# A change to a kernel

A Trainium2 kernel in raw Bass. Each change is traced through the code before it is run; then its result is given, and at the end why.

## The inputs

From the reference program:

~~~python
D_MODEL = 1024
BATCH = 1
SEQ = 2048
DEPTH = 2
DEC_BATCH = 8
DEC_SEQ = 1
PAST_LEN = 4096
PAGE_SIZE = 128
HEAD_DIM = 64
GROUP_W = D_MODEL // 4
CONV_W = GROUP_W
CONV_K = 3
RWKV_W = GROUP_W
RWKV_HEADS = RWKV_W // HEAD_DIM
LORA_W = 64
LORA_A = 64
RWKV_SHIFT_W = 3 * RWKV_W + LORA_W + LORA_A
MLA_HEADS = GROUP_W // HEAD_DIM
Q_RANK = 256
KV_RANK = 128
NOPE_DIM = 64
ROPE_DIM = 32
V_DIM = HEAD_DIM
MLA_W = MLA_HEADS * V_DIM
N_MEM = 256
MEM_HEADS = 4
MEM_W = MEM_HEADS * HEAD_DIM
D_MIX = CONV_W + RWKV_W + MLA_W + MEM_W
IN_SPLITS = (CONV_W, CONV_W, CONV_W, CONV_W, RWKV_SHIFT_W, RWKV_W, Q_RANK, KV_RANK, ROPE_DIM, MLA_W, MEM_W, MEM_W)
D_IN = 4 * CONV_W + RWKV_SHIFT_W + RWKV_W + Q_RANK + KV_RANK + ROPE_DIM + MLA_W + 2 * MEM_W
RWKV_SPLITS = (RWKV_W, RWKV_W, RWKV_W, LORA_W, LORA_A)
Q_BLOCK = 128
RMS_EPS = 1e-6
LNX_EPS = 64e-5
ROPE_BASE = 10000.0
DECAY_SCALE = 0.6065306597
MLA_SCALE = (NOPE_DIM + ROPE_DIM) ** -0.5
NEG_INF = -1e30
~~~

The reference program's inputs, by name, type and shape:

~~~text
x_prompt: float32 [1, 2048, 1024]
x_sample: float32 [8, 1, 1024]
cache_ckv: float32 [2, 320, 128, 128]
cache_krope: float32 [2, 320, 128, 32]
cache_mem_k: float32 [2, 8, 256, 4, 64]
cache_mem_v: float32 [2, 8, 256, 4, 64]
state_conv: float32 [2, 8, 2, 256]
state_rwkv_shift: float32 [2, 8, 896]
state_rwkv: float32 [2, 8, 4, 64, 64]
page_table: int32 [8, 32]
mem_prompt: float32 [1, 256, 1024]
pre_norm_g: float32 [2, 1024]
post_norm_g: float32 [2, 1024]
w_in: float32 [2, 1024, 3360]
w_out: float32 [2, 1024, 1024]
conv_w: float32 [2, 3, 256]
rwkv_mu: float32 [2, 896]
rwkv_w0: float32 [2, 256]
rwkv_w2: float32 [2, 64, 256]
rwkv_a0: float32 [2, 256]
rwkv_a2: float32 [2, 64, 256]
rwkv_k_k: float32 [2, 256]
rwkv_k_a: float32 [2, 256]
rwkv_r_k: float32 [2, 4, 64]
rwkv_lnx_g: float32 [2, 256]
rwkv_lnx_b: float32 [2, 256]
mla_q_norm_g: float32 [2, 256]
mla_w_uq: float32 [2, 256, 384]
mla_kv_norm_g: float32 [2, 128]
mla_w_uk: float32 [2, 128, 4, 64]
mla_w_uv: float32 [2, 128, 4, 64]
mem_norm_g: float32 [2, 1024]
w_mem_k: float32 [2, 1024, 256]
w_mem_v: float32 [2, 1024, 256]
~~~

## The kernel

This version passes the check below. Parts that the changes do not touch are left out, as marked.

~~~python
from contextlib import ExitStack
import concourse.bass as bass
import numpy as np
from concourse import mybir
F32 = mybir.dt.float32
BF16 = mybir.dt.bfloat16
I32 = mybir.dt.int32
ALU = mybir.AluOpType
ACT = mybir.ActivationFunctionType
AX = mybir.AxisListType.X
MULT, ADD, SUB, POW, MAX, MIN = ALU.mult, ALU.add, ALU.subtract, ALU.pow, ALU.max, ALU.min
P = 128
D = 1024
KD = D // P
L = 2
S = 2048
NS = 8
T = 256
NB = S // T
# ... lines 20 to 33 left out
STEPS = sum((b // 2 + 1) * 8 for b in range(NB))
GROUPS = [("wlal", 1792, 128), ("k", 1280, 256), ("r", 1024, 256), ("v", 1536, 256), ("ckv", 2432, 192),
          ("qd", 2176, 256), ("mq", 2848, 256), ("cx", 512, 256), ("cc", 256, 256), ("cb", 0, 256),
          ("cg", 768, 256), ("rg", 1920, 256), ("ag", 2592, 256), ("mg", 3104, 256)]
NG = len(GROUPS)
TILES = [(g, i, 128 * i, min(128, w - 128 * i)) for g, (_, _, w) in enumerate(GROUPS) for i in range((w + 127) // 128)]
NTILES = len(TILES)
BY_ACT = {"wlal", "k", "r", "v", "ckv", "qd", "mq", "cx"}
ACT_TILES = [t for t, x in enumerate(TILES) if GROUPS[x[0]][0] in BY_ACT]
# ... lines 43 to 48 stand in the diff
for _n, _c in VECS:
    VOFF[_n] = _o
# ... lines 51 to 60 left out
SPE = dict(norms=1, queries=2, latent=3, own=4, keys=5, lora=6, bonus=7, spread=8, mean=13, variance=14, turned=15)
SDV = dict(squares=1, roots=2, normed=3, rotated=4, own=5, shifted=6, keys=7, key_roots=8, decay=9, bonus=10, spread=11, out=16,
           centred=17, variance=18)
SAC = dict(queries=1, latent=2, tanh=3, lora=4, decay=5)
def loads_of_slot(g):
    return 16 * sum(2 if GROUPS[q][1] == 0 else 1 for q in range(g % 2, g + 1, 2))
# ... lines 67 to 94 left out
class Block:
    def __init__(self, l, block, m=None, e=None):
        self.m, self.e = m, e
        self.l, self.block, self.prompt = l, block, block is not None
        self.px = l * IT + block + 1 if self.prompt else l * IT
        self.ot = l * IT + (block if self.prompt else NB)
        if self.prompt:
            self.it, self.ip, self.tok, self.n, self.tiles = l * NB + block, l * NB + block, block * T, T, 2
        else:
            self.n, self.tiles = NS, 1
        self.ns = NS if block == 0 else 0
        self.unit = l * NS + block - 1 if block else None
        self.steps = 0
# ... lines 108 to 113 stand in the diff
    def at(self, it, k):
        return it * self.n + (k + self.base)
def build_program(nc, a):
    ctx = ExitStack()
    with ctx:
        def sb(name, shape, dt=F32):
            return ctx.enter_context(nc.sbuf_tensor(name, shape, dt))
        begun = []
        def sig(name, n, base=0):
            s = Sig(ctx, nc, name, n, base)
            if base:
                begun.append(s)
            return s
        cst = sb("cst", [P, NCONST])
# ... lines 128 to 133 stand in the diff
        pr = sb("pr", [P, 7, T + 1])
        halo = sb("halo", [P, 7])
        qd = sb("qd", [P, 2, T])
        ckr = sb("ckr", [P, T])
        krr = sb("krr", [RD, T])
        mq = sb("mq", [P, 2, T])
        cxs = sb("cxs", [P, 2, T])
# ... lines 141 to 176 left out
        mval = sb("mval", [P, NS, 2, 2]); msum = sb("msum", [P, NS, 2, 2]); sOT = sb("sOT", [P, NH, NS])
        sd = sb("sd", [P, 72]); dmx = sb("dmx", [8, 16]); fin = sb("fin", [P, 48])
# ... lines 179 to 184 stand in the diff
        heads = lambda t: t[:, :, :].rearrange("p a t -> p (a t)").rearrange("p (h t) -> p h t", t=P)
        flat3 = lambda t: t[:, :, :].rearrange("p a t -> p (a t)")
# ... lines 187 to 189 left out
        sqn = mix[:, 5:8, :]
        yy = cxs
# ... lines 192 to 200 left out
        ckvN = qd[:, 0, :].rearrange("p (t r) -> p t r", r=R)
# ... lines 202 to 271 left out
        s_mem = {n: sig("mem_" + n, c, int(n == "out")) for n, c in dict(ss=2, xn=2, tp=2, hT=1, kv=2, kvr=1, kt=1, out=64, pw=2, pr=2).items()}
# ... lines 273 to 285 left out
        s_hT = sig("h_ready", 2)
# ... lines 287 to 292 stand in the diff
        s_spo = sig("sample_roots_done", 3)
# ... lines 294 to 318 left out
        s_co = sig("latents_written", 32, base=1)
# ... lines 320 to 361 left out
        s_wou = sig("w_out_used", KD, base=1)
# ... lines 363 to 367 left out
        s_rw = sig("square_root_wanted", 2)
# ... lines 369 to 415 left out
        def tile_bank(t):
            return t % 4 if t < 15 else 6 + (t - 15 + (t > 18)) % 2 if t < 24 else 3
# ... lines 418 to 422 left out
        def _(sp):
# ... lines 424 to 428 left out
            def memory_loads(l):
                sl = bass.ds(l, 1)
                sp.wait_ge(s_pj.h, s_pj.at(l * NB, 0))
# ... lines 432 to 456 left out
            for l in range(L):
                sl = bass.ds(l, 1)
                count = [0]
                def put(dst, src):
                    sp.dma_start(dst, src).then_inc(s_lw.h, 16)
# ... lines 462 to 478 left out
                put(postg[:, :], a["post_norm_g"][sl, :].broadcast_to([P, D]))
# ... lines 480 to 489 left out
                def block(B):
                    rope_rows(B)
# ... lines 492 to 498 stand in the diff
                            sp.wait_ge(s_od.h, s_od.at(B.ot, 0))
# ... lines 500 to 506 left out
                def store_rows(ot, tok):
                    sp.wait_ge(s_of.h, s_of.at(ot, 1))
# ... lines 509 to 515 left out
                def in_weights(ip, g):
                    _, c0, w = GROUPS[g]
                    if g < 2:
                        sp.wait_ge(s_pj.h, s_pj.at(ip - 1, LAST[NG - 2 + g] + 1) if ip % NB else s_pj.at(ip, 0))
                    else:
                        sp.wait_ge(s_pj.h, s_pj.at(ip, LAST[g - 2] + 1))
                    w = 160 if GROUPS[g][0] == "ckv" else w
                    src = a["w_in"][sl, :, c0:c0 + w].rearrange("a (k p) n -> p (a k) n", p=P)
                    for k0, k1 in ([(0, KD)] if c0 else [(1, KD), (0, 1)]):
                        sp.dma_start(win[:, g % 2, k0:k1, 0:w], src[:, k0:k1, :]).then_inc(s_wi[g % 2].h, 16)
                def out_weights(it, ip, i):
                    last = ip % NB == NB - 1
                    if i < 2:
                        sp.wait_ge(s_wou.h, s_wou.at(it, 0))
                    elif i < 4 and last:
                        sp.wait_ge(s_pj.h, s_pj.at(ip, 25))
                    elif i < 4:
                        sp.wait_ge(s_mo.h, s_mo.at(ip, 1))
                    else:
                        sp.wait_ge(s_wou.h, s_wou.at(it, i - 3))
# ... lines 536 to 539 left out
                def prompt_block(B, m, e):
# ... lines 541 to 551 left out
                    else:
                        sp.wait_ge(s_od.h, s_od.at(B.ot, 0))
# ... lines 554 to 592 left out
                sp.wait_ge(s_od.h, s_od.at(B.ot, 0))
# ... lines 594 to 597 left out
            sp.wait_ge(s_co.h, L * NB * s_co.n + 1)
# ... lines 599 to 601 left out
        def _(pe):
            def mm(out, lhsT, rhs, start=True, stop=True):
                return pe.matmul(out, lhsT, rhs, start=start, stop=stop, skip_group_check=True)
# ... lines 605 to 609 left out
            def turn_memory(l):
                for j in range(2):
                    pe.wait_ge(s_mem["xn"].h, s_mem["xn"].at(l, j + 1))
                    for dt in range(KD):
# ... lines 614 to 616 left out
            def turn_x(px, j, k=1, bank=6):
                if j and bank == 6:
                    pe.wait_ge(s_hT.h, s_hT.at(px, j))
                pe.wait_ge(s_xn.h, s_xn.at(px, j + k))
                for dt in range(KD):
                    last = tr(PP[bank + dt // 4][:, (dt % 4) * P:(dt % 4 + 1) * P], xn[:, dt * P:(dt + 1) * P], P)
                last.then_inc(s_xt.h, k)
            def halves(bank, n, parts=P):
                return PP[bank][0:parts, :].rearrange("p (a t) -> p a t", a=2)[:, :, 0:n]
            def tile(B, t, k0=0, k1=KD):
                g, i, c, f = TILES[t]
                bank = tile_bank(t)
                if k0 == 0:
                    if i == 0:
# ... lines 631 to 637 stand in the diff
                    elif t in (19, 20):
                        pe.wait_ge(s_krt.h, s_krt.at(B.ip, t - 18))
                    elif t == 25:
                        pe.wait_ge(s_ar[1].h, pairs_done(B))
                    elif t == 26:
                        pe.wait_ge(s_pa.h, s_pa.at(B.ip, t))
                    elif t > 16:
                        pe.wait_ge(s_pa.h, s_pa.at(B.ip, t - 1))
                if f == 64:
                    for k in range(KD):
                        for j in range(2):
                            n = P + j * B.ns
                            last = mm(PP[bank][64 * j:64 * j + 64, 0:n], win[:, g % 2, k, c:c + 64], hT[:, k, j * P:j * P + n], k == 0, k == KD - 1)
                    last.then_inc(s_pj.h, 1)
                    return
                for k in range(k0, k1):
# ... lines 654 to 668 stand in the diff
                        latent_norms(B)
            def rest(B, n):
                for s in range(B.steps, B.steps + n):
                    if s < 16:
                        tile(B, 17 + s // 8, s % 8, s % 8 + 1)
                    elif s < 24:
                        h, t = (s - 16) // 2, s % 2
                        if s % 4 == 0:
                            pe.wait_ge(s_qn.h, s_qn.at(B.it, 1))
                            pe.wait_ge(s_pa.h, s_pa.at(B.ip, 18 + h // 2))
                        q = mm(PP[6 + h // 2][:, (h % 2) * T:(h % 2 + 1) * T], wuq[:, t, h, :], qd[:, t, :], t == 0, t == 1)
# ... lines 680 to 708 left out
            def lora(B):
                pe.wait_ge(s_of.h, s_of.at(B.ot, 0))
                pe.wait_ge(s_th.h, s_th.at(B.it, 1))
                for r0, bank in ((0, 4), (64, 5)):
                    for p in range(2):
                        last = mm(halves(bank, B.n)[:, p, :], w2a2[r0:r0 + 64, p * P:(p + 1) * P],
                                  pr[r0:r0 + 64, 6, 1:1 + B.n])
                last.then_inc(s_lo.h, 1)
            def key_norms(B):
                pe.wait_ge(s_sq.h, s_sq.at(B.it, 1))
                mm(halves(6, B.n), bones, T2[:, :, 0:B.n]).then_inc(s_sqd.h, 1)
            def latent_norms(B):
                pe.wait_ge(s_sq.h, s_sq.at(B.it, 2))
                mm(PP[7][:, 0:B.n], ones, sqn[:, 0, 0:B.n])
                mm(PP[7][:, T:T + B.n], ones, sqn[:, 1, 0:B.n]).then_inc(s_sqd.h, 1)
            def bonus(B):
                pe.wait_ge(s_sq.h, s_sq.at(B.it, 3))
# ... lines 726 to 732 stand in the diff
                    if j:
                        pe.wait_ge(s_ntr.h, s_ntr.at(ip, 2))
                        pe.wait_ge(s_anr.h, s_anr.at(ip, 1))
                    for p in range(2):
                        for i, src in enumerate((pr[:, 4 + p, 1 + j * P:1 + (j + 1) * P], Kt[:, p, j * P:(j + 1) * P],
# ... lines 738 to 856 left out
            def attention(B, l, m, e):
# ... lines 858 to 863 left out
                def turn(c):
# ... lines 865 to 867 left out
                    if c == 1:
                        pe.wait_ge(s_pa.h, s_pa.at(B.ip, NTILES - 2))
# ... lines 870 to 872 left out
                def values(x):
# ... lines 874 to 880 left out
                    for i in range(k):
                        first, final = x % (m + 1) == 0 and i == 0, x % (m + 1) == m and i == k - 1
# ... lines 883 to 888 left out
                for c in range(5):
                    if c == 2:
                        pe.wait_ge(s_pa.h, s_pa.at(B.ip, NTILES - 3))
# ... lines 892 to 928 left out
            def memory(B):
# ... lines 930 to 937 left out
                def values(j):
                    if j == 0:
                        pe.wait_ge(s_rw.h, s_rw.at(B.it, 2))
# ... lines 941 to 962 left out
            def project_out(B):
# ... lines 964 to 968 left out
                pe.wait_ge(s_mix.h, s_mix.at(B.ot, 1))
                if B.prompt:
                    pe.wait_ge(s_uvr.h, s_uvr.at(B.ip, 1))
                for i0, k in enumerate(OUT_ORDER):
# ... lines 973 to 985 left out
                    last.then_inc(s_wou.h, 1)
                    if B.last and i0 < 7:
                        decode(B.unit + 1, i0 + 1)
            def project_sample(B, i0, halves):
# ... lines 990 to 995 left out
                if halves[-1] == 1:
                    last.then_inc(s_wou.h, 1)
# ... lines 998 to 1003 left out
            def sample_step(B, i0):
                l = B.l
                if i0 == 1 and B.turns:
                    pe.wait_ge(s_hT.h, s_hT.at(B.px + 1, 1))
# ... lines 1008 to 1051 left out
                elif B.block == 4:
# ... lines 1053 to 1057 left out
                    elif i0 == 5:
                        pe.wait_ge(s_sdv.h, s_sdv.at(l, SDV["variance"]))
                        pe.wait_ge(s_hT.h, s_hT.at(B.px + 1, 2))
# ... lines 1061 to 1065 left out
            def decode(n, slot):
# ... lines 1067 to 1152 left out
            for l in range(L):
# ... lines 1154 to 1157 left out
                pe.wait_ge(s_mem["hT"].h, s_mem["hT"].at(l, 1))
# ... lines 1159 to 1182 left out
                def block(B, m, e):
                    pe.wait_ge(s_hT.h, s_hT.at(B.px, 2))
# ... lines 1185 to 1192 left out
                unit = l * NS + NS - 1
# ... lines 1194 to 1205 left out
                pe.wait_ge(s_mix.h, s_mix.at(B.ot, 1))
# ... lines 1207 to 1211 left out
        def _(v):
            def drain():
                v.drain()
            def scalars(ap, n):
                return ap.unsqueeze(2).broadcast_to([ap.shape[0], ap.shape[1], n])
# ... lines 1217 to 1223 left out
            def normalise_memory(l):
                for j in range(2):
                    v.wait_ge(s_mem["ss"].h, s_mem["ss"].at(l, j + 1))
                    last = v.tensor_scalar(st[:, 4 + j:5 + j], st[:, j:j + 1], 1.0 / D, EPS, MULT, ADD)
                    inverse_roots(s_mem["pw"], s_mem["pr"], last, l, j + 1)
                    v.tensor_scalar(memx[:, j, :], memx[:, j, :], st[:, 4 + j:5 + j], None, MULT).then_inc(s_mem["xn"].h, 1)
            def halves(bank, n, parts=P):
                return PP[bank][0:parts, :].rearrange("p (a t) -> p a t", a=2)[:, :, 0:n]
            def take_memory(l):
                v.wait_ge(s_mem["tp"].h, s_mem["tp"].at(l, 2))
                for i in range(4):
                    last = v.tensor_tensor(memT[:, 2 * i:2 * i + 2, :], halves(i, T), scalars(V("mn", 2 * i, 2), T), MULT)
# ... lines 1236 to 1244 stand in the diff
                v.tensor_tensor(d, pr[:, a0:a1, 0:n], cur, SUB)
                drain()
                v.tensor_tensor(d, d, scalars(V("mu", a0, a1 - a0), n), MULT)
                drain()
                v.tensor_tensor(cur, cur, d, ADD)
                v.tensor_copy(pr[:, a0:a1, 0:1], halo[:, a0:a1].unsqueeze(2)).then_inc(s_shift.h, 1)
                drain()
            def rwkv_prepare(B):
                it, n = B.it, B.n
                kx, rx, vx = (pr[:, i:i + 2, 1:1 + n] for i in (2, 0, 4))
                t1, t2, t3, s_, a_ = (t[:, :, 0:n] for t in (T1, T2, T3, sw, aa))
                shift(B, 6, 7, 1)
                if B.block:
                    decode_operands(B.unit)
# ... lines 1259 to 1263 left out
                if B.block:
                    decode_memory_scores(B.unit)
                shift(B, 4, 6, 7)
                if B.block:
                    decode_max(B.unit)
                    decode_shift(B.unit)
# ... lines 1270 to 1274 left out
                    v.tensor_tensor_scan(Ls[:, p, :], K("scan"), sw[:, p, :], 0.0, MULT, ADD)
                drain()
# ... lines 1277 to 1283 stand in the diff
                v.tensor_tensor(sqn[:, 1, 0:n], sqn[:, 1, 0:n], sqn[:, 2, 0:n], ADD).then_inc(s_sq.h, 1)
                rotate_keys(B)
                v.wait_ge(s_sqd.h, s_sqd.at(it, 1))
                v.tensor_scalar(t2, halves(6, n), 1e-12, None, ADD)
# ... lines 1288 to 1293 stand in the diff
                for p in range(2):
                    v.tensor_scalar(T2[:, p, 0:n], aa[:, p, 0:n], -1.0, V("ka", p), ADD, MULT)
# ... lines 1296 to 1307 left out
                tt = lambda t: t.rearrange("p a (j t) -> p a j t", j=2)
# ... lines 1309 to 1314 stand in the diff
                for t in range(2):
                    last = v.scalar_tensor_tensor(qd[:, t, 0:n], qd[:, t, 0:n], V("qn", t), sqn[:, 1, 0:n], MULT, MULT)
                last.then_inc(s_qn.h, 1)
                drain()
            def bonus(B):
                n = B.n
                v.wait_ge(s_sqd.h, s_sqd.at(B.it, 3))
                v.tensor_tensor(bon[:, :, 0:n], halves(3, n), pr[:, 4:6, 1:1 + n], MULT).then_inc(s_bor.h, 1)
            def convolve(n, taps, halves=(0, 1)):
                for p in halves:
                    v.tensor_scalar(T3[:, p, 0:n], taps[p][0], V("conv", p), None, MULT)
                    drain()
                    v.scalar_tensor_tensor(T3[:, p, 0:n], taps[p][1], V("conv", 2 + p), T3[:, p, 0:n], MULT, ADD)
# ... lines 1328 to 1334 stand in the diff
                q, x = qr[NOPE:NOPE + RD, :, :], Q96[NOPE:NOPE + RD, :, :]
# ... lines 1336 to 1341 left out
                v.tensor_scalar(keysT[NOPE:NOPE + RD, :, bass.ds(B.tok, T)], krr[:, :].unsqueeze(1).broadcast_to([RD, NH, T]), 1.0, None, MULT)\
                    .then_inc(s_kvd.h, 1)
            def convolution(B, part):
# ... lines 1345 to 1348 left out
                seen_tiles(B, 19)
                v.tensor_tensor(mix[:, 0:2, :], mix[:, 0:2, :], T3[:, :, :], MULT)
# ... lines 1351 to 1365 left out
            def rwkv_chunks(B):
                ip = B.ip
                def level_block(lev, j):
                    if lev:
                        v.wait_ge(s_q.h, s_q.at(ip, (lev - 1) * 2 + j + 1))
                    v.tensor_tensor(Om[j], An[j], mlev[:, lev + 1:lev + 2, :].broadcast_to([P, NH, 64]), MULT).then_inc(s_om.h, 1)
                for j in range(2):
# ... lines 1373 to 1387 left out
                    for c in range(2):
                        Q, X = slice(64 * c, 64 * c + 64), slice(64 - 64 * c, 128 - 64 * c)
# ... lines 1390 to 1392 left out
                    v.tensor_tensor(xi, K("id64").unsqueeze(1).broadcast_to([P, 2 * NH, 64]), xi, SUB).then_inc(s_grr.h, 1)
# ... lines 1394 to 1397 left out
                for lev in range(5):
# ... lines 1399 to 1405 left out
                    for j in range(2):
# ... lines 1407 to 1412 left out
                        v.tensor_tensor(XI[j][:, 0, 2:4, :], XI[j][:, 0, 2:4, :], d, SUB).then_inc(s_xxr.h, 1)
                    drain()
                for j in range(2):
                    for c in range(2):
                        Q = slice(64 * c, 64 * c + 64)
# ... lines 1418 to 1446 left out
            def variance(B):
                n = B.n
                v.wait_ge(s_lv.h, s_lv.at(B.it, 1))
                v.tensor_scalar(T1[:, :, 0:n], halves(2, n), 1.0 / HD, LN_EPS, MULT, ADD).then_inc(s_rw.h, 1)
# ... lines 1451 to 1462 left out
            def attention(B, l, m, e):
                n0, n = steps_before(l, m, e), 8 * (m + 1)
                def masked_max(c):
                    row, kc, _, _, _ = chunk_of(c, m)
                    w, bank = chunk_width(B, c, m), PP[score_bank(c)]
# ... lines 1468 to 1491 left out
            def gate_attention(B):
                n = B.n
                v.wait_ge(s_uv.h, s_uv.at(B.ot, 1))
# ... lines 1495 to 1515 left out
            def memory_out(B):
                v.wait_ge(s_mo.h, s_mo.at(B.ip, 1))
                v.scalar_tensor_tensor(mix[:, 6:8, :], mix[:, 6:8, :], 0.5, halves(2, T), MULT, MULT).then_inc(s_mix.h, 1)
# ... lines 1519 to 1539 left out
            def sample_latents(B):
                l, n = B.l, NS
                v.wait_ge(s_pa.h, s_pa.at(B.ip, NTILES))
# ... lines 1543 to 1568 left out
                v.tensor_tensor(sownr, qr2[:, :, 0:n], skrr.unsqueeze(1).broadcast_to([RD, NH, n]), MULT).then_inc(s_sdv.h, 1)
# ... lines 1570 to 1575 left out
            def sample_prepare(B):
# ... lines 1577 to 1602 left out
                v.wait_ge(s_sac.h, s_sac.at(l, SAC["lora"]))
# ... lines 1604 to 1671 left out
            def sample_finish(l):
                v.wait_ge(s_spe.h, s_spe.at(l, SPE["mean"]))
                pair = lambda t: t[:, 0:2 * NS].rearrange("p (k b) -> p k b", b=NS)
# ... lines 1675 to 1678 left out
                v.tensor_scalar(sinv, pair(PP[1]), 1.0 / HD, LN_EPS, MULT, ADD).then_inc(s_sdv.h, 1)
# ... lines 1680 to 1712 left out
            def decode_shift(n):
# ... lines 1714 to 1721 left out
                v.tensor_tensor(sd[:, 40:48].rearrange("p (t h) -> p t h", t=2), sd[:, 64:72].rearrange("p (t h) -> p t h", t=2),
                                PP[7][:, 404:408].unsqueeze(1).broadcast_to([P, 2, NH]), SUB).then_inc(s_dm2.h, 1)
# ... lines 1724 to 1737 left out
            def sample_memory(l):
                v.reciprocal(msum[:, :, :, :].rearrange("p b a h -> p (b a h)"), msum[:, :, :, :].rearrange("p b a h -> p (b a h)"))
                drain()
                for h in range(2):
                    H = slice(64 * h, 64 * h + 64)
# ... lines 1743 to 1757 left out
            for l in range(L):
# ... lines 1759 to 1783 left out
                def block(B, m, e):
# ... lines 1785 to 1809 left out
                    elif B.last:
# ... lines 1811 to 1814 left out
                        decode_operands(B.unit + 1)
                        decode_memory_scores(B.unit + 1)
                        decode_max(B.unit + 1)
                        decode_shift(B.unit + 1)
# ... lines 1819 to 1824 stand in the diff
                decode_finish(n)
# ... lines 1826 to 1835 left out
        def _(act):
            ctx.enter_context(nc.allow_non_contiguous_dma(reason="rows of small states"))
            act.wait_ge(s_const.h, 32)
            for l in range(L):
# ... lines 1840 to 1854 left out
                def sum_squares(px, tiles=2, out=flat3(OO)):
# ... lines 1856 to 1859 left out
                    for j in range(tiles):
                        if j:
                            act.drain()
                        act.activation(out[:, 0:D], rows_of(px)[:, j, :], ACT.Square, accum_out=st[:, j:j + 1]).then_inc(s_ss.h, 2 // tiles)
# ... lines 1864 to 1869 left out
                def take_h(px, j, cols, k=1, bank=6):
                    act.wait_ge(s_xt.h, s_xt.at(px, j + k))
                    w = cols.stop - cols.start
                    for dt in range(KD):
                        last = act.mul(hT[:, dt, cols], PP[bank + dt // 4][:, (dt % 4) * P:(dt % 4) * P + w], V("pre", dt))
                    last.then_inc(s_hT.h, k)
                def tile_cols(j):
                    return slice(j * P, (j + 1) * P)
                def take_tile(B, t, o):
                    f = TILES[t][3]
                    bank = tile_bank(t)
                    act.wait_ge(s_pj.h, s_pj.at(B.ip, t + 1))
                    if f == 64:
                        if B.ns:
                            act.activation(sproj[0:f, t, :], PP[bank][f:P, P:P + NS], ACT.Copy)
                        for j in range(2):
                            J = slice(j * P, (j + 1) * P)
                            act.activation(krp[:, J], PP[bank][f * j + RD:f * j + 2 * RD, 0:P], ACT.Copy)
                            last = act.activation(o[:, J], PP[bank][f * j:f * j + RD, 0:P], ACT.Copy)
                        last.then_inc(s_pa.h, 1)
# ... lines 1890 to 1896 stand in the diff
                           "mq": mq, "cx": cxs}
                    def take(name):
# ... lines 1899 to 1904 stand in the diff
                                o = dst[name][:, i, 1:1 + n]
                            else:
                                o = dst[name][:, i, 0:n]
                            take_tile(B, t, o)
                            if B.block:
                                decode(B.unit, t)
                    def halves(bank, m, parts=P):
                        return PP[bank][0:parts, :].rearrange("p (a t) -> p a t", a=2)[:, :, 0:m]
                    def tanh():
                        act.wait_ge(s_shift.h, s_shift.at(it, 1))
                        act.activation(pr[0:64, 6, 1:1 + n], pr[0:64, 6, 1:1 + n], ACT.Tanh).then_inc(s_th.h, 1)
# ... lines 1916 to 1929 left out
                    act.wait_ge(s_co.h, s_co.at(it, 0))
# ... lines 1931 to 1936 left out
                    act.wait_ge(s_rw.h, s_rw.at(it, 1))
# ... lines 1938 to 1943 left out
                def decode(n, t):
                    def keys(g, order):
                        act.wait_ge(s_dt.h, s_dt.at(n, order))
                        act.activation(kTs[g % 4], PP[4 + g % 2][:, :], ACT.Copy).then_inc(s_dtr.h, 1)
                    def rotary(half, order):
                        act.wait_ge(s_dt.h, s_dt.at(n, order))
                        act.activation(krT[half], PP[6][:, :], ACT.Copy).then_inc(s_dtr.h, 1)
                    if t == 0:
                        keys(0, 1)
                        keys(1, 2)
                    elif t == 2:
                        keys(2, 3)
                        keys(3, 4)
                    elif t == 3:
                        rotary(0, 5)
                        act.wait_ge(s_qb.h, s_qb.at(n, 1))
                        act.activation(flat3(SA), PP[7][:, 0:256], ACT.Copy).then_inc(s_qbr.h, 1)
                    elif t == 5:
                        act.wait_ge(s_ds.h, s_ds.at(n, 1))
                        keys(4, 6)
                        keys(5, 7)
                        rotary(1, 8)
                        keys(6, 9)
                        keys(7, 10)
                    elif t == 6:
                        act.wait_ge(s_ds.h, s_ds.at(n, 2))
                        act.activation(dS, PP[7][:, 0:2 * P], ACT.Copy).then_inc(s_dsr.h, 1)
                    elif t == 9:
                        act.wait_ge(s_dm2.h, s_dm2.at(n, 1))
                        sc = PP[6][:, 0:2 * P].rearrange("p (g x) -> p g x", x=32)
                        pb = Pb.rearrange("p (g c h) -> p g c h", g=8, h=NH)
                        for h in range(NH):
                            act.activation(pb[:, :, :, h], sc[:, :, h:16:NH], ACT.Exp, bias=sd[:, 28 + h:29 + h], scale=MLA_SCALE,
                                           accum_out=sd[:, 52 + h:53 + h])
                        act.activation(sd[:, 48:52], sd[:, 32:36], ACT.Exp, scale=MLA_SCALE)
                        act.activation(sd[:, 56:64], sd[:, 40:48], ACT.Exp, scale=MEM_SCALE).then_inc(s_dxe.h, 1)
                    elif t == 10:
                        act.wait_ge(s_dv.h, s_dv.at(n, 1))
                        for j in range(4):
                            last = act.activation(dav4[32 * j:32 * j + NH, :], PP[7][32 * j:32 * j + NH, 256:384], ACT.Copy)
                        last.then_inc(s_dvc.h, 1)
                def finish(B):
                    it, w = B.ot, min(B.n, P)
                    act.wait_ge(s_wou.h, s_wou.at(it, KD))
                    for j in range(B.tiles):
                        for i in range(2):
                            last = act.activation(junk[0:w, (2 * j + i) * 512:(2 * j + i + 1) * 512], PP[B.bank + 2 * j + i][0:w, :], ACT.Square,
# ... lines 1991 to 1995 left out
                def variance_root(B):
                    act.wait_ge(s_rw.h, s_rw.at(B.it, 2))
                    act.activation(T1[:, :, :], T1[:, :, :], ACT.Ln)
                    act.drain()
                    act.activation(T1[:, :, :], T1[:, :, :], ACT.Exp, scale=-0.5).then_inc(s_rd.h, 1)
# ... lines 2001 to 2008 stand in the diff
                            act.activation(nats[j][:, p, :, :], PP[4 + p][:, 0:3 * P].rearrange("p (a t) -> p a t", t=P), ACT.Copy).then_inc(s_ntr.h, 1)
                    def queries(i):
                        act.wait_ge(s_qp.h, s_qp.at(B.it, i + 1))
                        H = slice(2 * i, 2 * i + 2)
                        x = PP[6 + i][:, :].rearrange("p (a t) -> p a t", a=2)
                        act.activation(Q96[0:NOPE, H, :], x[0:NOPE], ACT.Copy)
                        act.activation(qr[NOPE:NOPE + RD, H, :], x[NOPE:NOPE + RD], ACT.Copy)
                        act.activation(Q96[NOPE:NOPE + RD, H, :], x[NOPE + RD:P], ACT.Copy).then_inc(s_qpr.h, 1)
                    def level(lev):
                        for j in range(2):
# ... lines 2019 to 2021 left out
                            act.activation(Qs[j][:, 0:2, :], PP[2 * j][:, 0:P].rearrange("p (a t) -> p a t", t=64), ACT.Copy)
                            act.activation(Qs[j][:, 2:4, :], PP[2 * j + 1][:, 0:P].rearrange("p (a t) -> p a t", t=64), ACT.Copy).then_inc(s_qrd.h, 1)
                    def rwkv_out(n):
# ... lines 2025 to 2027 left out
                        act.activation(yy[:, :, n * 64:(n + 1) * 64], PP[4 + n % 2][:, 0:P].rearrange("p (a t) -> p a t", a=2), ACT.Copy).then_inc(s_yr.h, 1)
# ... lines 2029 to 2047 left out
                    act.wait_ge(s_co.h, s_co.at(B.it, 0))
                    act.activation(ckvN, PP[7][:, 0:T].rearrange("p (a t) -> p a t", a=2), ACT.Copy)
                    act.activation(kro[:, :, :], PP[7][:, T:T + 2 * RD].rearrange("p (a t) -> p a t", a=2), ACT.Copy).then_inc(s_krt.h, 1)
                    act.wait_ge(s_krt.h, s_krt.at(ip, 1))
                    for out, src in ((a["ckv"], ckvN), (a["krope"], kro[:, :, :])):
                        act.dma_start(out[sl, bass.ds(B.tok, T), :].rearrange("a (t p) c -> p (a t) c", p=P), src).then_inc(s_co.h, 16)
                    level(2)
                    act.wait_ge(s_kr.h, s_kr.at(B.it, 2))
                    act.activation(vals[:, bass.ds(B.block * 2, 2), :], PP[6][:, :].rearrange("p (a t) -> p a t", a=2), ACT.Copy).then_inc(s_krt.h, 1)
# ... lines 2057 to 2139 left out
                def sample_queries():
# ... lines 2141 to 2143 left out
                    act.activation(krs, PP[1][0:NS, 2 * P:2 * P + RD], ACT.Copy).then_inc(s_sac.h, 1)
                    act.wait_ge(s_spe.h, s_spe.at(l, SPE["latent"]))
                    act.activation(ql[:, :, :], PP[0][:, 0:32].rearrange("p (h b) -> p h b", h=NH), ACT.Copy).then_inc(s_sac.h, 1)
                def sample_gates():
# ... lines 2148 to 2150 left out
                    act.wait_ge(s_spe.h, s_spe.at(l, SPE["lora"]))
# ... lines 2152 to 2183 left out
        def _(pool):
# ... lines 2185 to 2196 left out
            def root(want, done, it, n, ap, k=1):
# ... lines 2198 to 2201 left out
                pool.tensor_tensor(ap, ap, half.broadcast_to(list(ap.shape)), POW).then_inc(done.h, k)
# ... lines 2203 to 2211 left out
            def out_roots(B):
                w, k = min(B.n, P), 2 // B.tiles
                for j in range(B.tiles):
                    root(s_pw, s_pr, B.ot, (j + 1) * k, st[0:w, 32 + j:33 + j], k)
            for l in range(L):
                def memory_roots(l):
                    for j in range(2):
                        root(s_mem["pw"], s_mem["pr"], l, j + 1, st[:, 4 + j:5 + j])
# ... lines 2220 to 2228 left out
                pool.drain()
                def gather(b, q):
# ... lines 2231 to 2240 stand in the diff
                    for q in range(3):
                        gather(B.block, q)
# ... lines 2243 to 2248 stand in the diff
                        pool.tensor_tensor(sinv, sinv, mhalf[:, :].unsqueeze(2).broadcast_to([P, 2, NS]), POW).then_inc(s_spo.h, 1)
                    out_roots(B)
# ... lines 2251 to 2253 left out
                out_roots(Block(l, None))
# ... lines 2255 to 2257 left out
         ("shift_p", (L, 896)), ("shift_s", (L, NS, 896)), ("st_p", (L, NH, HD, HD)), ("st_s", (L, NS, NH, HD, HD))]
def kernel(**inputs):
# ... lines 2260 to 2266 stand in the diff
    q, c = np.arange(P)[:, None], np.arange(P)[None, :]
    arrays["fm"] = np.where(c <= q, 0.0, NEG).astype(ml_dtypes.bfloat16)
    args = {k: nc.dram_tensor(f"in_{k}", x.shape, mybir.dt.from_np(x.dtype), kind="ExternalInput").ap()
            for k, x in arrays.items()}
    for k, shape in _OUTS:
        args[k] = nc.dram_tensor(f"out_{k}", shape, F32, kind="ExternalOutput").ap()
# ... lines 2273 to 2281 left out
~~~

## The check

Each version is built for the chip and then run in the instruction-level simulator with its race detector on. The run must end, and the outputs must be finite and agree with the reference within bounds. A version can fail by a data race, a semaphore race, a deadlock, NaN or inf, wrong values, a read of memory that it has not written, or a refusal by the build. The simulator fills memory that was never written with NaN and refuses most reads of bytes that still belong to an earlier tile.

## Change 1, to the kernel above

~~~diff
--- before.py
+++ after.py
@@ -43,6 +43,8 @@
 LAST = [max(t for t, x in enumerate(TILES) if x[0] == g) for g in range(NG)]
 DVE_TILES = [t for t, x in enumerate(TILES) if GROUPS[x[0]][0] not in BY_ACT]
 OUT_ORDER = [0, 1, 4, 5, 6, 7, 2, 3]
+PAIRS = [t for t, x in enumerate(TILES) if t < 17 and x[1] == 0 and GROUPS[x[0]][2] == 256]
+NPAIR = len(PAIRS)
 VECS = [("pre", 8), ("conv", 6), ("mu", 7), ("w0", 2), ("a0", 2), ("kk", 2), ("ka", 2), ("rk", 2),
         ("lg", 2), ("lb", 2), ("qn", 2), ("kn", 1), ("mn", 8)]
 VOFF, _o = {}, 0
@@ -108,6 +110,8 @@
         self.turns = self.prompt and block + 1 < NB
         self.last = self.prompt and block + 1 == NB
         self.bank = 0 if self.last else 4
+        self.fast = bool(block)
+        self.fp = l * (NB - 1) + block - 1 if self.fast else None
 class Sig:
     def __init__(self, ctx, nc, name, n, base=0):
         self.h, self.n, self.base = ctx.enter_context(nc.semaphore(name)), n, base
@@ -128,6 +132,7 @@
         fmask = sb("fmask", [P, P], BF16)
         win = sb("win", [P, 2, KD, 256])
         wout = sb("wout", [P, 2, D])
+        wsum = sb("wsum", [P, 2, 3, KD // 2, P])
         hT = sb("hT", [P, KD, T + NS])
         sproj = sb("sproj", [P, NTILES, NS])
         mix = sb("mix", [P, 8, T])
@@ -179,6 +184,9 @@
         pgi = sb("pgi", [P, NS], I32); pgf = sb("pgf", [P, NS]); idf = sb("idf", [P, 5, NS])
         idc = sb("idc", [P, 5, NS], I32); zerof = sb("zerof", [P, 1]); mhalf = sb("mhalf", [P, 1])
         PP = [ctx.enter_context(nc.psum_tensor(f"bank{i}", [P, 512], F32)) for i in range(8)]
+        tsum = wout[:, :, :].rearrange("p a (b k t) -> p (a b) k t", b=2, k=KD // 2)
+        first = [mix[:, 0, 0:P], mix[:, 0, P:T]]
+        partial = mix[:, 1, :].rearrange("p (a t) -> p a t", a=2)
         keysT = kv[0:NOPE + RD, 0:8192].rearrange("p (h s) -> p h s", h=NH)
         vals = kv[:, 8192:12288].rearrange("p (t c) -> p t c", c=256)
         xn = swaa[:, :, :].rearrange("p a t -> p (a t)")
@@ -287,6 +295,11 @@
         s_wi = [sig(f"w_in_loaded{i}", loads_of_slot(NG - 2 + i)) for i in range(2)]
         s_pj = sig("projected", NTILES, base=1)
         s_pa = sig("projection_read", NTILES)
+        s_px = sig("pair_first_bank_done", NPAIR)
+        s_p1 = sig("pair_first_product_copied", NPAIR)
+        s_pp = sig("pair_read", NPAIR)
+        s_ws = sig("weight_sums_ready", 4 * NPAIR)
+        s_tc = sig("token_sums_ready", 1)
         s_spe = sig("sample_products_done", max(SPE.values()))
         s_sdv = sig("sample_vector_steps_done", max(SDV.values()))
         s_sac = sig("sample_scalar_steps_done", max(SAC.values()))
@@ -492,7 +505,7 @@
                     for g in range(2 if B.block else 0, NG):
                         if g == 3 and B.block:
                             store_rows(B.ot - 1, B.tok - T)
-                        if g == 4:
+                        if g == 11:
                             out_weights(B.ot, B.ip, 0)
                             out_weights(B.ot, B.ip, 1)
                         if g == 6 and B.turns:
@@ -631,7 +644,11 @@
                         pe.wait_ge(s_wi[g % 2].h, s_wi[g % 2].at(B.ip, loads_of_slot(g)))
                     if f == 64:
                         pe.wait_ge(s_kc.h, s_kc.at(B.ip, 1))
-                    if 4 <= t < 15:
+                    if B.fast and t in (7, 8):
+                        pe.wait_ge(s_pp.h, s_pp.at(B.fp, 2))
+                    elif B.fast and t in (17, 18):
+                        pe.wait_ge(s_pp.h, s_pp.at(B.fp, NPAIR))
+                    elif 4 <= t < 15:
                         pe.wait_ge(s_pa.h, s_pa.at(B.ip, t - 3))
                     elif t == 15:
                         pe.wait_ge(s_rw.h, s_rw.at(B.it, 1))
@@ -654,15 +671,66 @@
                     last = mm(PP[bank][0:f, 0:T + B.ns], win[:, g % 2, k, c:c + f], hT[:, k, 0:T + B.ns], k == 0, k == KD - 1)
                 if k1 == KD:
                     last.then_inc(s_pj.h, 1)
+            def pair(B, i):
+                t = PAIRS[i]
+                g = TILES[t][0]
+                w, x, s = win[:, g % 2], hT, wsum[:, (B.fp * NPAIR + i) % 2]
+                halfK = KD // 2
+                X, Y = tile_bank(t), tile_bank(t + 1)
+                def product(bank, q, weights, tokens):
+                    for k in range(halfK):
+                        last = mm(PP[bank][:, q * P:(q + 1) * P], weights[:, k, :], tokens[:, k, :], k == 0, k == halfK - 1)
+                    return last
+                A = [[w[:, a * halfK:(a + 1) * halfK, f * P:(f + 1) * P] for a in range(2)] for f in range(2)]
+                H = [[x[:, a * halfK:(a + 1) * halfK, j * P:(j + 1) * P] for j in range(2)] for a in range(2)]
+                pe.wait_ge(s_wi[g % 2].h, s_wi[g % 2].at(B.ip, loads_of_slot(g)))
+                if i == 1:
+                    pe.wait_ge(s_pa.h, s_pa.at(B.ip, 1))
+                elif i in (2, 3, 5):
+                    pe.wait_ge(s_pp.h, s_pp.at(B.fp, {2: 1, 3: 3, 5: 4}[i]))
+                elif i == 4:
+                    pe.wait_ge(s_pa.h, s_pa.at(B.ip, 9))
+                elif i == 6:
+                    pe.wait_ge(s_rw.h, s_rw.at(B.it, 1))
+                n = B.fp * NPAIR + i
+                product(X, 0, A[0][0], H[0][0])
+                product(X, 1, A[0][1], H[1][0])
+                if i == 0:
+                    pe.wait_ge(s_tc.h, s_tc.at(B.fp, 1))
+                pe.wait_ge(s_ws.h, 4 * n + 2)
+                product(X, 2, s[:, 0], tsum[:, 1]).then_inc(s_px.h, 1)
+                decode(B.unit, t)
+                product(Y, 3, A[1][1], tsum[:, 3])
+                product(Y, 0, A[1][0], tsum[:, 0])
+                pe.wait_ge(s_ws.h, 4 * n + 3)
+                product(Y, 1, s[:, 1], tsum[:, 2])
+                pe.wait_ge(s_ws.h, 4 * n + 4)
+                product(Y, 2, s[:, 2], H[1][1]).then_inc(s_pj.h, 2)
+                decode(B.unit, t + 1)
             def project(B):
                 if 1 <= B.block <= 5:
                     pe.wait_ge(s_sbk.h, s_sbk.at(B.l, B.block))
+                if B.fast:
+                    tile(B, 0)
+                    decode(B.unit, 0)
+                    for i in range(3):
+                        pair(B, i)
+                    tile(B, 7)
+                    decode(B.unit, 7)
+                    tile(B, 8)
+                    lora(B)
+                    decode(B.unit, 8)
+                    pair(B, 3)
+                    key_norms(B)
+                    pair(B, 4)
+                    latent_norms(B)
+                    pair(B, 5)
+                    pair(B, 6)
+                    return
                 for t in range(17):
                     tile(B, t)
                     if t == 8:
                         lora(B)
-                    if B.block:
-                        decode(B.unit, t)
                     if t == 10:
                         key_norms(B)
                     elif t == 12:
@@ -726,7 +794,10 @@
                 mm(halves(3, B.n), bones, T2[:, :, 0:B.n]).then_inc(s_sqd.h, 1)
             def rwkv_chunks(B):
                 ip = B.ip
-                pe.wait_ge(s_pa.h, s_pa.at(ip, 15))
+                if B.fast:
+                    pe.wait_ge(s_pp.h, s_pp.at(B.fp, 6))
+                else:
+                    pe.wait_ge(s_pa.h, s_pa.at(ip, 15))
                 bonus(B)
                 pe.wait_ge(s_rt.h, s_rt.at(B.it, 1))
                 def natural(j):
@@ -1236,9 +1307,36 @@
                 last.then_inc(s_mem["hT"].h, 1)
             def seen_tiles(B, k):
                 v.wait_ge(s_pa.h, s_pa.at(B.ip, k))
+            def token_sums(B):
+                h = [[hT[:, a * 4:(a + 1) * 4, j * P:(j + 1) * P] for j in range(2)] for a in range(2)]
+                v.wait_ge(s_hT.h, s_hT.at(B.px + 1, 2))
+                v.wait_ge(s_wou.h, s_wou.at(B.ot, 6))
+                v.tensor_tensor(tsum[:, 0], h[0][1], h[0][0], SUB)
+                v.tensor_tensor(tsum[:, 2], h[1][1], h[0][1], SUB)
+                drain()
+                v.tensor_tensor(tsum[:, 1], h[1][1], tsum[:, 0], SUB)
+                drain()
+                v.tensor_tensor(tsum[:, 3], h[1][0], tsum[:, 1], SUB).then_inc(s_tc.h, 1)
+            def take_pair(B, i, dst):
+                t = PAIRS[i]
+                X, Y = (PP[tile_bank(t + a)][:, :].rearrange("p (q t) -> p q t", q=4) for a in range(2))
+                v.wait_ge(s_p1.h, s_p1.at(B.fp, i + 1))
+                v.tensor_tensor(dst[:, 0, :].rearrange("p (a t) -> p a t", a=2), X[:, 1:3, :],
+                                first[i % 2].unsqueeze(1).broadcast_to([P, 2, P]), ADD)
+                drain()
+                v.wait_ge(s_pj.h, s_pj.at(B.ip, t + 2))
+                v.tensor_tensor(partial, Y[:, 0:2, :], dst[:, 0, P:T].unsqueeze(1).broadcast_to([P, 2, P]), ADD)
+                drain()
+                v.tensor_tensor(dst[:, 0, P:T], Y[:, 2, :], partial[:, 0, :], ADD)
+                v.tensor_tensor(dst[:, 1, 0:P], Y[:, 3, :], partial[:, 1, :], ADD)
+                v.tensor_tensor(dst[:, 1, P:T], Y[:, 0, :], partial[:, 1, :], ADD).then_inc(s_pp.h, 1)
+                drain()
             def shift(B, a0, a1, seen):
                 n = B.n
-                seen_tiles(B, seen)
+                if B.fast and a1 - a0 == 2:
+                    take_pair(B, seen // 2 - 1, pr[:, a0:a1, 1:1 + n])
+                else:
+                    seen_tiles(B, seen)
                 cur = pr[:, a0:a1, 1:1 + n]
                 d = T3[:, 0:a1 - a0, 0:n]
                 v.tensor_copy(halo[:, a0:a1], pr[:, a0:a1, n:n + 1].rearrange("p a o -> p (a o)"))
@@ -1277,7 +1375,12 @@
                 v.tensor_tensor(T3[:, :, :], Ls[:, :, :], sw[:, :, :], SUB).then_inc(s_sg.h, 1)
                 if B.block:
                     decode_finish(B.unit)
-                seen_tiles(B, 11)
+                if B.fast:
+                    v.wait_ge(s_co.h, s_co.at(it, 0))
+                    take_pair(B, 3, qd)
+                    seen_tiles(B, 9)
+                else:
+                    seen_tiles(B, 11)
                 v.tensor_tensor(sqn[:, 0, 0:n], ckr[:, 0:n], ckr[:, 0:n], MULT)
                 v.tensor_tensor(sqn[:, 1:3, 0:n], qd[:, :, 0:n], qd[:, :, 0:n], MULT)
                 drain()
@@ -1288,6 +1391,8 @@
                 v.wait_ge(s_sqd.h, s_sqd.at(B.it, 2))
                 v.tensor_scalar(sqn[:, 0, 0:n], PP[7][:, 0:n], 1.0 / R, EPS, MULT, ADD)
                 v.tensor_scalar(sqn[:, 1, 0:n], PP[7][:, T:T + n], 1.0 / 256, EPS, MULT, ADD).then_inc(s_rw.h, 1)
+                if B.fast:
+                    take_pair(B, 4, mq)
                 v.wait_ge(s_rd.h, s_rd.at(it, 1))
                 v.tensor_tensor(t1, t1, t2, MULT)
                 drain()
@@ -1309,6 +1414,9 @@
                 v.tensor_tensor(KR[:, :, :, 0, :], tt(T1[:, :, :]), tt(eK[:, :, :]), MULT)
                 v.tensor_tensor(KR[:, :, :, 1, :], tt(rx), tt(eP[:, :, :]), MULT).then_inc(s_rt.h, 1)
                 drain()
+                if B.fast:
+                    take_pair(B, 5, cxs)
+                    take_pair(B, 6, u[:, :, 2:2 + T])
             def latents(B):
                 n = B.n
                 v.scalar_tensor_tensor(ckr[:, 0:n], ckr[:, 0:n], V("kn"), sqn[:, 0, 0:n], MULT, MULT)
@@ -1328,7 +1436,8 @@
                     drain()
                     v.scalar_tensor_tensor(T3[:, p, 0:n], u[:, p, 2:2 + n], V("conv", 4 + p), T3[:, p, 0:n], MULT, ADD)
             def convolution_input(B):
-                seen_tiles(B, 17)
+                if not B.fast:
+                    seen_tiles(B, 17)
                 v.tensor_tensor(u[:, :, 2:2 + T], u[:, :, 2:2 + T], cxs[:, :, :], MULT).then_inc(s_cv.h, 1)
             def rotary(B, part):
                 cos, sin = (cs[NOPE:NOPE + RD, i:i + 1, :].broadcast_to([RD, NH, T]) for i in range(2))
@@ -1819,6 +1928,8 @@
                     if B.block < 5:
                         drain()
                         v.tensor_copy(st[:, 47:48], st[:, 46:47]).then_inc(s_sbk.h, 1)
+                    if B.turns:
+                        token_sums(B)
                     residual(B)
                 prompt_loop(lambda: v, block, l)
                 B, n = Block(l, None), l * NS + NS - 1
@@ -1890,7 +2001,11 @@
                         return
                     if B.ns:
                         act.activation(sproj[0:f, t, :], PP[bank][0:f, T:T + NS], ACT.Copy)
-                    act.activation(o, PP[bank][0:o.shape[0], 0:T], ACT.Copy).then_inc(s_pa.h, 1)
+                    tiles = {7: 7, 17: 9}.get(t, 1) if B.fast else 1
+                    act.activation(o, PP[bank][0:o.shape[0], 0:T], ACT.Copy).then_inc(s_pa.h, tiles)
+                def copy_first(B, i):
+                    act.wait_ge(s_px.h, s_px.at(B.fp, i + 1))
+                    act.activation(first[i % 2], PP[tile_bank(PAIRS[i])][:, 0:P], ACT.Copy).then_inc(s_p1.h, 1)
                 def begin(B):
                     it, n, w = B.it, B.n, min(B.n, P)
                     dst = {"wlal": pr[:, 6:7], "k": pr[:, 2:4], "r": pr[:, 0:2], "v": pr[:, 4:6], "qd": qd,
@@ -1899,6 +2014,11 @@
                         for t, (g, i, c, f) in enumerate(TILES):
                             if GROUPS[g][0] != name:
                                 continue
+                            if B.fast and t in PAIRS:
+                                copy_first(B, PAIRS.index(t))
+                                decode(B.unit, t)
+                                decode(B.unit, t + 1)
+                                return
                             if name == "ckv":
                                 o = ckr[:, 0:n] if i == 0 else krr[:, 0:n]
                             elif name in ("wlal", "k", "r", "v"):
@@ -2001,8 +2121,11 @@
                 def block(B, m, e):
                     ip = B.ip
                     begin(B)
-                    take_tile(B, 15, u[:, 0, 2:2 + T])
-                    take_tile(B, 16, u[:, 1, 2:2 + T])
+                    if B.fast:
+                        copy_first(B, 6)
+                    else:
+                        take_tile(B, 15, u[:, 0, 2:2 + T])
+                        take_tile(B, 16, u[:, 1, 2:2 + T])
                     def natural(j):
                         act.wait_ge(s_nt.h, s_nt.at(ip, j + 1))
                         for p in range(2):
@@ -2231,10 +2354,31 @@
                     dst, cache, g = (pieces[q], "cache_ckv", 16) if q < 4 else (krg, "cache_krope", 4)
                     pool.indirect_dma_start(dst, None, a[cache].rearrange("l n (g k) r -> (l n g) (k r)", g=g),
                                             bass.IndirectOffsetOnAxis(ap=idc[:, q, b:b + 1], axis=0)).then_inc(s_dg[q].h, 16)
+                def weight_sums(B, i):
+                    g, n = TILES[PAIRS[i]][0], B.fp * NPAIR + i
+                    w, s, q = win[:, g % 2], wsum[:, n % 2], 4
+                    A = [[w[:, a * q:(a + 1) * q, f * P:(f + 1) * P] for a in range(2)] for f in range(2)]
+                    pool.wait_ge(s_wi[g % 2].h, s_wi[g % 2].at(B.ip, loads_of_slot(g)))
+                    if i >= 2:
+                        pool.wait_ge(s_pj.h, s_pj.at(B.ip, PAIRS[i - 2] + 2))
+                    else:
+                        pool.wait_ge(s_pj.h, s_pj.at(B.ip - 1, 17))
+                    pool.tensor_tensor(A[1][0], A[1][0], A[1][1], ADD).then_inc(s_ws.h, 1)
+                    pool.drain()
+                    pool.tensor_tensor(s[:, 0], A[1][0], A[0][0], SUB).then_inc(s_ws.h, 1)
+                    pool.drain()
+                    pool.tensor_tensor(s[:, 1], A[1][1], s[:, 0], SUB).then_inc(s_ws.h, 1)
+                    pool.tensor_tensor(s[:, 2], A[0][1], s[:, 0], SUB).then_inc(s_ws.h, 1)
                 def block(B, m, e):
+                    if B.fast:
+                        weight_sums(B, 1)
+                        weight_sums(B, 2)
                     pool.wait_ge(s_wi[0].h, s_wi[0].at(B.ip, loads_of_slot(4)))
                     pool.tensor_copy(win[:, 0, :, 160:176], win[:, 0, :, 144:160])
                     pool.tensor_copy(win[:, 0, :, 176:192], win[:, 0, :, 128:144]).then_inc(s_kc.h, 1)
+                    if B.fast:
+                        for i in range(3, NPAIR):
+                            weight_sums(B, i)
                     if B.turns:
                         x_roots(B.px + 1)
                     pool.wait_ge(s_y.h, s_y.at(B.ip, 4))
@@ -2243,6 +2387,8 @@
                     pool.wait_ge(s_mo.h, s_mo.at(B.ip, 1))
                     gather(B.block, 3)
                     gather(B.block, 4)
+                    if B.turns:
+                        weight_sums(Block(l, B.block + 1), 0)
                     step = {0: SDV["roots"], 1: SDV["key_roots"], 4: SDV["variance"]}
                     if B.block in step:
                         pool.wait_ge(s_sdv.h, s_sdv.at(l, step[B.block]))
@@ -2260,7 +2406,7 @@
     import concourse.bacc as bacc
     import ml_dtypes
     from concourse.bass_utils import run_bass_kernel_spmd
-    nc = bacc.Bacc("TRN2", target_bir_lowering=False, num_devices=1)
+    nc = bacc.Bacc("TRN2", target_bir_lowering=False, num_devices=1, dynamic_dma_scratch_size=4096)
     arrays = {k: np.ascontiguousarray(x) for k, x in inputs.items()}
     arrays["cst"] = constants()
     arrays["cs"] = rope_tables()
~~~

### Trace

1. The diff, hunk by hunk.
- `PAIRS`, `NPAIR`: first tiles of the 256-wide groups below 17.
- `Block.fast`, `Block.fp`.
- New SBUF tensor `wsum`.
- Aliases: `tsum` on `wout`; `first` on `mix[:,0]`; `partial` on `mix[:,1]`.
- Semaphores `s_px`, `s_p1`, `s_pp`, `s_ws`, `s_tc`.
- SP: the first two `out_weights` move from g=4 to g=11.
- PE `tile`: t 7, 8, 17, 18 wait on `s_pp`.
- PE `pair`, fast `project`; `rwkv_chunks` waits on `s_pp`.
- DVE `token_sums`, `take_pair`, with calls in `shift`, `rwkv_prepare`, `block`; `seen_tiles(B, 17)` dropped when fast.
- ACT: `s_pa` increments of 7 and 9; `copy_first`.
- Pool `weight_sums`, which rewrites part of `win` in place.
- DMA scratch set to 4096.

2. Indices. Tiles: wlal 0, k 1-2, r 3-4, v 5-6, ckv 7-8, qd 9-10, mq 11-12, cx 13-14, cc 15-16, then 17-26. PAIRS = [1,3,5,9,11,13,15], NPAIR = 7. Banks (X,Y): (1,2), (3,0), (1,2), (1,2), (3,0), (1,2), and tile 15→6, 16→7. Groups 1,2,3,5,6,7,8 give `win` slots 1,0,1,1,0,1,0. `fp` runs 0..6 and 7..13.

3. Algebra. Write a11=A[0][0], a12=A[0][1], a21=A[1][0], a22=A[1][1]. Pool: a21←S1=a21+a22; s0=S1−a11=S2; s1=a22−S2=a11−a21; s2=a12−S2. DVE: t0=b12−b11, t1=b22−t0, t2=b22−b12, t3=b21−t1. Then dst[0,:P]=P2+P1=C11; dst[0,P:]=U2=P1+P6; partial=(U2+P5, U2+P7); C12=partial0+P3; C21=partial1+a22·t3; C22=partial1+P5. That is Winograd's scheme with the sign of T4 folded into t3. Each product's group closes before the next `start` in that bank, and the Trainium skill, PSUM — Partial Sum Buffer, states that such a start clears bits, not data. Values are right in exact arithmetic.

4. Counts per fast block. `s_pj`: 1+6+2+8=17, plus tiles 17-26 gives 27. `s_pa`: tile 0→1, tile 7→8, tile 8→9, tile 17→18, then single steps to 27. Waits at 1, 9, 18 and above land on steps; those at 11, 15, 17 are bypassed when fast. `s_ws`: four per pair, order 0 (previous block's end), 1..6, matching `4*n+k`. `s_pj` moves by 2 to t+2 = 3,5,7,11,13,15,17; printed waits use those values or `LAST+1`, the same ones. All counts equal the declared periods.

5. PSUM reuse. Pair 1 overwrites bank 0 after `s_pa` 1. Pair 2 follows `s_pp` 1. Tiles 7, 8 (banks 3, 0) follow `s_pp` 2. Pair 3 follows `s_pp` 3, pair 4 `s_pa` 9, pair 5 `s_pp` 4. Tiles 17, 18 (banks 6, 7) follow `s_pp` 7. `bonus` writes bank 3 after `s_pp` 6. Could ACT and DVE share bank X? DVE waits `s_p1` after the copy, and PE stops writing X at `s_px`. Pair 6 waits `s_rw` 1, raised by the last DVE read of `PP[7]`, the wait tile 15 had.

6. Deadlock? The DVE order is pairs 0,1,2 (`seen` 7 → i=2), 3, then `s_sq` 2, `s_rw` 1, pair 4, `s_rt`, pairs 5, 6. PE's `latent_norms` comes after pair 4, which needs only `s_pa` 9; DVE's `take_pair(4)` comes after `s_sqd` 2. PE's `bonus` now needs `s_pp` 6, raised after `s_rt`; DVE's `bonus` is a separate function whose call site is left out. SP's g=11 now waits `s_wou.at(it,0)`, already met. Pool's `weight_sums(next,0)` needs group 1 of the next block, loaded in `prompt_block`, whose lines are left out. No cycle appears in the printed lines.

7. `tsum` on `wout`. Are the projection-out reads finished? `s_wou.at(B.ot, 6)` with base 1 and n=8 is met after six increments. Steps 6 and 7 (i=6,7) read weights; `out_weights` i≥4 waits `s_wou.at(it, i-3)`, which suggests four buffers, with i=2,3,6,7 outside `wout`. The destination lines are left out. The later load into `wout` is issued at g=11, after g=10's wait for `s_pj.at(ip, 17)`, raised by pair 6's last matmul; matmuls complete in program order, so every `tsum` read precedes it.

8. `wsum` reuse. Slot is n%2 with n=7·fp+i. For i≥2 the wait is pair i−2's `s_pj`. For i=1 the slot belonged to the previous block's pair 6, for i=0 to pair 5; `s_pj.at(ip-1, 17)` covers both. The in-place write to A[1][0] is disjoint from A[0][*] read early; PE reads A[1][0] after `s_ws` 4n+2, which follows a `drain`. The reload of the slot waits for `s_pj`, which follows `s_ws` 4n+4. Pool partitions map one to one.

9. `first` written by ACT after `s_px` i+1 only. Has DVE finished reading the previous `first[i%2]`? i=2: PE waited `s_pp` 1. i=3: `s_pp` 3. i=5: `s_pp` 4. i=6: `s_rw` 1 precedes `take_pair(4)` on DVE, so PE's wait does not cover the read of `first[0]` by pair 4. i=4: PE had passed `s_pp` 3 at pair 3, covered. For i=6 ACT's own history matters: `begin` holds `act.wait_ge(s_rw.h, s_rw.at(it, 1))`, the same count, and `copy_first(5)`, which rests on `s_pp` 4, i.e. pair 3. Neither covers `take_pair(4)`.

10. Follow it. DVE: `s_rw`+1, then `take_pair(B, 4, mq)` reads `first[0]`. PE: pair 5 (`s_pp` 4), decodes 13, 14, pair 6 (`s_rw` 1, `s_ws`), `s_px` 7. Pool's `weight_sums(6)` waits `s_pj` 13 and group 8's load, which waits `s_pj` 13: PE only. ACT: `copy_first(B, 6)` writes `first[0]`. No printed wait names `s_pp` 5 anywhere. An indirect edge would need PE's `decode` 11-14 or ACT lines 1916-1943 to wait on a DVE increment after `take_pair(4)`. DVE's decode steps in `rwkv_prepare` (`decode_finish` last) all precede `take_pair(3)`. The next DVE increments after `s_pp` 5 are `s_sq` 3 and `s_rt`; `s_rt` is waited by PE in `rwkv_chunks`, after pair 6. ACT's lines 1938-1943 are left out; in the printed lines the write is unordered against the read, first at block 1.

11. Remaining places. `qd` written by DVE follows `s_co.at(it, 0)`. DVE writes to `u`, `cxs`, `mq` precede their DVE readers with a `drain`. `partial` is DVE-only within the block; tile 17's copy toward `mix` follows `s_pp` 7. Each DVE op has one PSUM input. `wsum` adds 2·3·4·128·4 = 12288 bytes per partition; the scratch shrinks from 16384 to 4096, freeing 12288. The total cannot be formed, and the Trainium skill does not say whether 4096 suffices for the gathers.

12. Weighing. Algebra, counts and bank waits close. The write of `first[0]` in `copy_first(B, 6)` has no printed edge from `take_pair(B, 4)`'s read; timing probably keeps values right, yet the race detector looks at ordering. It holds on every schedule unless left-out ACT lines supply an edge. Build refusal over space and a hidden deadlock rank below. A data race is expected.

Verdict before the run: it fails with a data race (chance of passing: 30 in 100).

### Result

The version failed with a data race.

~~~text
RaceCondition: Single-core race (core 0)
WRITE(mix) without proper synchronization with prior op READ(mix) which is DVE instruction #341, but this WRITE is only synchronized with DVE instructions through #340.
Prior Instruction I-23566 : DVE TensorTensor wait:S[pair_first_product_copied]>=5 out=[dt.float32@mq_set:[[512, 128], [1, 256]]] in=[dt.float32@bank3_set+128:[[512, 128], [1, 256]], dt.float32@mix_set:[[2048, 128], [0, 2], [1, 128]]] op=AluOpType.add 
Current Instruction I-32116 : ACT Activation wait:S[pair_first_bank_done]>=7 out=[dt.float32@mix_set:[[2048, 128], [1, 128]]] in=[dt.float32@bank6_set:[[512, 128], [1, 128]], 0, 1, 0] func=ActivationFunctionType.Copy  update:S[pair_first_product_copied]++1
~~~

## Trying a fix

Steps 9 and 10 found this fault. The DVE read in `take_pair(B, 4, mq)` is I-23566 (wait `>=5`, `bank3_set+128`); the ACT write in `copy_first(B, 6)` is I-32116 (wait `>=7`, `bank6_set`). The repair needs `s_pp` 5 before the copy; guarding `copy_first` covers every reuse of `first`.

~~~diff
--- before.py
+++ after.py
@@ -2005,4 +2005,6 @@
                     act.activation(o, PP[bank][0:o.shape[0], 0:T], ACT.Copy).then_inc(s_pa.h, tiles)
                 def copy_first(B, i):
+                    if i >= 2:
+                        act.wait_ge(s_pp.h, s_pp.at(B.fp, i - 1))
                     act.wait_ge(s_px.h, s_px.at(B.fp, i + 1))
                     act.activation(first[i % 2], PP[tile_bank(PAIRS[i])][:, 0:P], ACT.Copy).then_inc(s_p1.h, 1)
~~~

`s_pp` reaches `i - 1` only after pair `i - 2` has read `first[i % 2]`, so the overwrite is ordered. For pairs 2 to 5 the PE waits already imply it. For pair 6, ACT has waited for `s_rw` 1 in `begin`, so DVE needs nothing later from ACT before `s_pp` 5, and no cycle appears. The main risk is a second race hidden by the first, among uses of `wout`, `mq` or `u` in left-out lines. Chance of passing: 71 in 100.

The patched version passed the check.

The run confirms that no race, deadlock or wrong value remains in the simulator; the patched version was not run on a chip. The patch cures the fault and gives up no part of the change. Since `s_pp` 5 is raised by the last step of `take_pair(B, 4, mq)`, while `first[0]` is read by its first, the copy for pair 6 also loses its overlap with the later steps.

"covers every reuse of `first`" is too wide: `if i >= 2` leaves pairs 0 and 1, whose reuse across blocks it does not guard. The waits for pairs 2 to 5 repeat existing order. The try's reason for no cycle omits that DVE also needs `s_p1` 5 from ACT's `copy_first(B, 4)`; where `begin` calls it is left out, but `begin` as a whole comes before `copy_first(B, 6)`, and the run ended.

## Why change 1 failed

A write must be ordered after the earlier reads of its bytes on another engine, here by a semaphore chain from DVE that starts at or after the read; the message reports that this write was ordered only after the DVE instruction before the read. Before the change, ACT copied the tiles straight to their destinations, and `first` did not exist. Tile 15's wait on `s_rw` guarded PSUM banks only.

The Trainium skill, Trainium Architecture — The Big Picture, calls unsynchronised access between engines a real hazard. On a chip, an early copy would put pair 6's product into `mq`.

The trace in hindsight. Steps 9 and 10 decided it, naming the exact pair, block 1 and the missing `s_pp` 5.

Two slips, neither affecting the finding:
- Step 4, "`LAST+1`, the same ones": `LAST+1` is also 1 (wlal), 9 (ckv) and the odd values 19 to 27, and ACT's `take_tile` waits at `t + 1`, which adds values such as 8 and 18; all are reached by single steps.
- Step 6, pair 4 "needs only `s_pa` 9": it also waits on `s_wi` and on `s_ws` 4n+2 to 4n+4.

Steps 6, 7, 10 and 11 rested on left-out lines; step 7's four buffers and step 10's `s_sq` 3 were guesses. The message settles that no hidden line supplied the edge. The patched version differs by one guarded wait, so space, the 4096 scratch, deadlock and `tsum` are cleared for the build and simulator.

To carry over. When a change adds an alternating staging buffer between two engines, check for every index i that the writer is ordered, by its own waits or through a chain, after the reader's read for i−2. A wait kept from older code for a PSUM bank may fire one instruction before the new SBUF read.
